# A change to a kernel

A Trainium2 kernel in raw Bass. Each change is traced through the code before it is run; then its result is given, and at the end why.

## The inputs

From the reference program:

~~~python
D_MODEL = 1024
BATCH = 1
SEQ = 256
DEPTH = 2
MIX_WIDTH = D_MODEL
N_MIX_GROUPS = 4
GROUP_WIDTH = MIX_WIDTH // N_MIX_GROUPS
HEAD_DIM = 64
N_HEADS_G = GROUP_WIDTH // HEAD_DIM
NORM_EPS = 1e-6
NEG_INF = -1e30
ROPE_THETA = 500000.0
ROPE_DIMS = HEAD_DIM // 4
RET_THETA = 10000.0
RET_CHUNK = 128
MOBA_BLOCK = 256
MOBA_TOPK = 3
SSM_D_INNER = GROUP_WIDTH
SSM_HEADDIM = 64
SSM_HEADS = SSM_D_INNER // SSM_HEADDIM
SSM_NGROUPS = 2
SSM_D_STATE = 128
SSM_CONV = 4
SSM_CHUNK = 256
SSM_CONV_CH = SSM_D_INNER + 2 * SSM_NGROUPS * SSM_D_STATE
NSA_CMP_BLOCK = 32
NSA_CMP_STRIDE = 16
NSA_CMP_HIDDEN = 256
NSA_SLC_BLOCK = 64
NSA_SLC_TOPK = 16
NSA_WINDOW = 512
NSA_FORCE_BONUS = 1e6
PEER_HEADS = 8
PEER_NKEYS = 128
PEER_EXPERTS = PEER_NKEYS * PEER_NKEYS
PEER_KEY_DIM = 128
PEER_TOPK = 16
PEER_TOKEN_BLOCK = 128
Q_BLOCK = 128
SEQ_MULTIPLE = 256
IN_COLS = sum(w for _, w in IN_SPLITS)
kernel_name = 'hybrid_ret_moba_ssd_nsa_peer'
_drawn_inputs = setup_inputs
def setup_inputs(seed: int = 0) -> dict:
    key = jax.random.key(seed)
    k = jax.random.split(key, 23)
    f32 = jnp.float32
    L = DEPTH
    def normal(kk, shape, scale):
        return scale * jax.random.normal(kk, shape, f32)
    def gain(kk, shape):
        return 1.0 + 0.05 * jax.random.normal(kk, shape, f32)
    flat_cmp = NSA_CMP_BLOCK * HEAD_DIM
    dt0 = jnp.exp(jax.random.uniform(k[7], (L, SSM_HEADS), f32, math.log(1e-3), math.log(1e-1)))
    return {
        'x': normal(k[0], (BATCH, SEQ, D_MODEL), 1.0),
        'norm_mix': gain(k[1], (L, D_MODEL)),
        'w_in': normal(k[2], (L, D_MODEL, IN_COLS), D_MODEL ** -0.5),
        'ret_norm': gain(k[3], (L, GROUP_WIDTH)),
        'ssm_conv_w': normal(k[4], (L, SSM_CONV, SSM_CONV_CH), SSM_CONV ** -0.5),
        'ssm_conv_b': normal(k[5], (L, SSM_CONV_CH), 0.02),
        'ssm_dt_bias': dt0 + jnp.log(-jnp.expm1(-dt0)),
        'ssm_a_log': jnp.log(jax.random.uniform(k[8], (L, SSM_HEADS), f32, 1.0, 16.0)),
        'ssm_d': gain(k[9], (L, SSM_HEADS)),
        'ssm_norm': gain(k[10], (L, SSM_D_INNER)),
        'nsa_pe_k': normal(k[11], (L, NSA_CMP_BLOCK, HEAD_DIM), 0.1),
        'nsa_w1_k': normal(k[12], (L, flat_cmp, NSA_CMP_HIDDEN), flat_cmp ** -0.5),
        'nsa_w2_k': normal(k[13], (L, NSA_CMP_HIDDEN, HEAD_DIM), NSA_CMP_HIDDEN ** -0.5),
        'nsa_pe_v': normal(k[14], (L, NSA_CMP_BLOCK, HEAD_DIM), 0.1),
        'nsa_w1_v': normal(k[15], (L, flat_cmp, NSA_CMP_HIDDEN), flat_cmp ** -0.5),
        'nsa_w2_v': normal(k[16], (L, NSA_CMP_HIDDEN, HEAD_DIM), NSA_CMP_HIDDEN ** -0.5),
        'w_out': normal(k[17], (L, MIX_WIDTH, D_MODEL), MIX_WIDTH ** -0.5),
        'norm_ffn': gain(k[18], (L, D_MODEL)),
        'peer_wq': normal(k[19], (L, D_MODEL, PEER_HEADS * 2 * PEER_KEY_DIM), D_MODEL ** -0.5),
        'peer_keys': normal(k[20], (L, PEER_HEADS, 2, PEER_NKEYS, PEER_KEY_DIM), PEER_KEY_DIM ** -0.5),
        'peer_u': normal(k[21], (L, PEER_EXPERTS, D_MODEL), D_MODEL ** -0.5),
        'peer_v': normal(k[22], (L, PEER_EXPERTS, D_MODEL), PEER_HEADS ** -0.5),
        'norm_final': gain(k[6], (D_MODEL,)),
    }
def setup_inputs(seed=0):
    import zlib
    import numpy as np
    out = dict(_drawn_inputs(seed))
    spreads = {}
    factors = {'nsa_pe_k': 4.192}
    for name, (base, spread) in spreads.items():
        noise = np.random.default_rng([zlib.crc32(name.encode()), seed]).standard_normal(out[name].shape)
        drawn = base * np.exp(spread * noise) if base else spread * noise
        out[name] = jnp.asarray(drawn.astype(out[name].dtype))
    for name, factor in factors.items():
        out[name] = (out[name] * factor).astype(out[name].dtype)
    return out
~~~

## The kernel

This version passes the check below. Parts that the changes do not touch are left out, as marked.

~~~python
from contextlib import ExitStack
import numpy as np
import concourse.bass as bass
from concourse import mybir
F32 = mybir.dt.float32
F32R = mybir.dt.float32r
F16 = mybir.dt.float16
U32 = mybir.dt.uint32
ALU = mybir.AluOpType
ACT = mybir.ActivationFunctionType
AX = mybir.AxisListType
P = 128
DEPTH, SEQ, D = 2, 256, 1024
TT = SEQ // P
DC = D // P
# ... lines 16 to 19 left out
CONV = 4
CMP_LEN, CMP_STRIDE = 32, 16
NCMP = (SEQ - CMP_LEN) // CMP_STRIDE + 1
# ... lines 23 to 29 left out
N_XBC, N_PROJ, N_OUT, N_WQ = 3, 18, 4, 8
OUT0 = N_PROJ
WQ0 = OUT0 + N_OUT
PROJ = [0, 1, 2, 3, 4, 5, 6, 11, 12, 13, 14, 15, 16, 17]
SPLIT = PROJ + [OUT0 + k for k in range(N_OUT)] + [WQ0 + k for k in range(N_WQ)]
KEY0 = 2 * (WQ0 + N_WQ)
N_KEYS = 2
U0 = KEY0 + N_KEYS
HK = KEYS // 2
# ... lines 39 to 57 left out
QT_BANK = (0, 1, 4, 5)
# ... lines 59 to 63 left out
CONSTS = {}
# ... lines 65 to 71 left out
PARAMS = {}
# ... lines 73 to 79 left out
def shape_constants():
    c = np.zeros((P, NCONST), np.float32)
    def put(name, a):
        lo, hi = CONSTS[name]
# ... lines 84 to 99 left out
        both = [np.concatenate([co, co], 1), np.concatenate([-si, si], 1)]
# ... lines 101 to 125 left out
class Signals:
    def __init__(self, sem):
        self.s_par = sem("s_par")
        self.landed = [sem(f"landed{i}") for i in range(SLOTS)]
        self.piece_done = sem("piece_done")
        self.mix_hi = sem("mix_hi")
        self.mix_used = sem("mix_used")
        self.mix_lo = sem("mix_lo")
# ... lines 134 to 138 left out
        self.hh_ready = sem("hh_ready")
        self.hl_ready = sem("hl_ready")
        self.sq_ready = sem("sq_ready")
        self.diag_ready = sem("diag_ready")
# ... lines 143 to 145 left out
        self.h_done = sem("h_done")
# ... lines 147 to 168 left out
        self.x_added = sem("x_added")
        self.qt_evac = sem("qt_evac")
        self.key_done = sem("key_done")
        self.key_evac = sem("key_evac")
# ... lines 173 to 176 left out
        self.o_ready = sem("o_ready")
        self.w_done = sem("w_done")
        self.w_used = sem("w_used")
# ... lines 180 to 185 stand in the diff
        def sb(name, shape, dt=F32):
            return ctx.enter_context(nc.sbuf_tensor(name, shape, dt))
# ... lines 188 to 196 left out
        id_in = ctx.enter_context(nc.semaphore("id_in"))
        p_sq = ctx.enter_context(nc.semaphore("p_sq"))
# ... lines 199 to 223 left out
        X = sb("X", [P, TT, D])
        WF = sb("WF", [P, D])
        ring = sb("ring", [P, SLOTS, PIECE])
        HX = sb("HX", [P, 2, DC, SEQ], F32R)
        HH, HL = HX[:, 0, :, :], HX[:, 1, :, :]
        WH = sb("WH", [P, 2, PIECE], F32R)
        WL = sb("WL", [P, 2, PIECE], F32R)
        G = sb("G", [P, KEYS, SEQ])
        CN = sb("CN", [P, NCONST])
        PR = sb("PR", [P, NPARAM])
        ones = sb("ones", [P, P])
        DG = sb("DG", [P, TT, P])
        NS = sb("NS", [P, 16])
        ssum = NS[:, 0:4].rearrange("p (t h) -> p t h", t=TT)
        mean, root, rs, nt = (NS[:, i:i + TT] for i in (4, 6, 8, 10))
# ... lines 239 to 244 left out
        PS = ctx.enter_context(nc.psum_tensor("PS", [P, 8, 512], F32))
        def cn(name, lo=0, hi=None):
            a, b = CONSTS[name]
            return CN[:, a + lo:(b if hi is None else a + hi)]
        def pr(name, lo=0, hi=None):
            a, b = PARAMS[name]
            return PR[:, a + lo:(b if hi is None else a + hi)]
        ident = cn("ident")
        Gf = G[:, :, :].rearrange("p e t -> p (e t)")
        used = [0]
        def region(width):
            lo = used[0]
# ... lines 257 to 260 left out
        XC = region(6 * SEQ).rearrange("p (b n) -> p b n", b=6)
# ... lines 262 to 275 left out
        BL = region(2 * CHUNKS * 32).rearrange("p (s j c) -> p s j c", s=2, j=CHUNKS)
# ... lines 277 to 284 left out
        def small(n):
            lo = _s[0]
            _s[0] += n
            assert _s[0] <= 256
            return SM[:, lo:lo + n]
# ... lines 290 to 299 left out
        rrs_ps, grs_ps = PS[:, 7, 0:8], PS[:, 7, 8:12]
        rvar, rrs, gnt, rroot, groot = (small(8) for _ in range(5))
# ... lines 302 to 307 stand in the diff
        EQ = late(0, 2048).rearrange("p (h k a) -> p h k a", h=HEADS, k=TOPK)
        EQ2 = late(2048, 2048).rearrange("p (h k a) -> p h k a", h=HEADS, k=TOPK)
# ... lines 310 to 328 left out
        GH, GL = HL[:, 0:SLOTS, :], HL[:, SLOTS:2 * SLOTS, :]
        bank = [PS[:, b, :] for b in range(8)]
        def h_part(k, c):
            return bank[H_BANK[k][c // 2]][:, c % 2 * SEQ:(c % 2 + 1) * SEQ]
        with nc.Block() as block:
            @block.sync
            def _(sp):
                for k in range(4):
                    t, h = k // 2, k % 2 * 512
                    sp.dma_start(X[:, t, h:h + 512], x_t[:, t, h:h + 512]).then_inc(x_in[k], 16)
                sp.dma_start(cn("ident"), consts[:, 0:P]).then_inc(id_in, 16)
                for layer in range(DEPTH):
# ... lines 341 to 347 stand in the diff
                            sp.wait_ge(last.vlo_ready, TILES - SLOTS + (s - V0) % SLOTS + 1)
                        sp.dma_start(ring[:, s, :], stream[layer, s]).then_inc(L.landed[s], 16)
                    if layer == 0:
                        sp.dma_start(CN[:, P:NCONST], consts[:, P:NCONST]).then_inc(cn_in, 16)
                        sp.dma_start(WF[:, :], w_last).then_inc(wf_in, 16)
                    with sp.Fori(1, U0 // SLOTS + 1) as r:
                        for s in range(SLOTS):
                            sp.wait_ge(L.piece_done, r * SLOTS + (s - SLOTS + 1))
                            sp.dma_start(ring[:, s, :], stream[layer, r * SLOTS + s]).then_inc(L.landed[s], 16)
                    for n in range(SLOTS * (U0 // SLOTS + 1), U0 + SLOTS):
                        sp.wait_ge(L.piece_done, n - SLOTS + 1)
                        sp.dma_start(ring[:, n % SLOTS, :], stream[layer, n]).then_inc(L.landed[n % SLOTS], 16)
                    with sp.Fori(0, TILES // SLOTS) as r:
                        for s in range(SLOTS):
                            sp.wait_ge(L.lo_ready, r * SLOTS + (s + 1))
                            n = U0 + SLOTS + s
                            sp.dma_start(ring[:, n % SLOTS, :], stream[layer, r * SLOTS + n]).then_inc(L.landed[n % SLOTS], 16)
                    with sp.Fori(0, TILES // SLOTS - 1) as r:
                        for s in range(SLOTS):
                            sp.wait_ge(L.vlo_ready, r * SLOTS + (s + 1))
                            n = V0 + SLOTS + s
                            sp.dma_start(ring[:, n % SLOTS, :], stream[layer, r * SLOTS + n]).then_inc(L.landed[n % SLOTS], 16)
                for t in range(TT):
                    sp.wait_ge(f_out, t + 1)
                    sp.dma_start(out_t[:, t, :], X[:, t, :]).then_inc(stored, 16)
                sp.wait_ge(wf_in, 16)
                sp.wait_ge(stored, 16 * TT)
            @block.gpsimd
            def _(pool):
                for layer in range(DEPTH):
                    L = signals[layer]
                    last = signals[layer - 1]
                    nc.gpsimd.memset(BL[:, :, :, NCMP:32], 0.0).then_inc(padded, 1)
                    nc.gpsimd.memset(HV[:, :, :, :, :], 0.0).then_inc(padded, 1)
                    def low(b, slot, done):
                        nc.gpsimd.tensor_tensor(WL[:, b, :], ring[:, slot, :], WH[:, b, :].bitcast(F32),
                                                ALU.subtract).then_inc(done, 1)
                    pieces = [slot_of(u, k) for u in SPLIT for k in range(2)]
                    for q, n in enumerate(pieces):
                        pool.wait_ge(L.mix_hi, q + 1)
                        if q >= 2:
                            pool.wait_ge(L.piece_done, pieces[q - 2] + 1)
                        elif layer > 0:
# ... lines 391 to 399 stand in the diff
                        low(k % 2, (U0 + k) % SLOTS, L.lo_ready)
                    with pool.Fori(1, TILES // SLOTS) as r:
                        for s in range(SLOTS):
                            pool.wait_ge(L.hi_ready, r * SLOTS + (s + 1))
                            pool.wait_ge(L.piece_done, r * SLOTS + (U0 + s - 1))
                            low(s % 2, (U0 + s) % SLOTS, L.lo_ready)
                    def low_g(s, tile, value):
                        pool.wait_ge(L.gh_ready, value)
                        nc.gpsimd.tensor_tensor(GL[:, s, :], G[:, tile, :], GH[:, s, :].bitcast(F32),
                                                ALU.subtract).then_inc(L.gl_ready, 1)
# ... lines 410 to 417 left out
            def _(pe):
                for layer in range(DEPTH):
                    L = signals[layer]
                    last = signals[layer - 1]
                    def piece(n):
                        pe.wait_ge(L.landed[n % SLOTS], 16 * (n // SLOTS + 1))
                        return ring[:, n % SLOTS, :]
# ... lines 425 to 436 stand in the diff
                    def parts(s):
                        return [W[:, s % 2, :].rearrange("p (c m) -> p c m", c=DC) for W in (WH, WL)]
                    def by_column(u, b, first=0):
                        for k in range(2):
                            q = 2 * SPLIT.index(u) + k
                            o = bank[b][:, k * SEQ:(k + 1) * SEQ]
                            wh, wl = parts(q)
                            pe.wait_ge(L.mix_hi, q + 1)
                            for i, c in enumerate(range(DC)):
                                if first and k == 0:
                                    pe.wait_ge(L.hl_ready, first - 1 + i + 1)
                                nc.tensor.matmul(o, wh[:, c, :], HH[:, c, :], start=(i == 0), stop=False)
                                mm = nc.tensor.matmul(o, wh[:, c, :], HL[:, c, :], start=False, stop=False)
                            mm.then_inc(L.mix_used, 1)
                            pe.wait_ge(L.mix_lo, q + 1)
                            for c in range(DC):
                                mm = nc.tensor.matmul(o, wl[:, c, :], HH[:, c, :], start=False, stop=(c == DC - 1))
                            mm.then_inc(L.piece_done, 1)
                    def by_token(u, b, k):
                        q = 2 * SPLIT.index(u) + k
                        wh, wl = [W[:, q % 2, :].rearrange("p (c m) -> p c m", c=DC // 2) for W in (WH, WL)]
                        def product(h, w, c, t):
                            return nc.tensor.matmul(bank[b][:, t * 256:(t + 1) * 256],
# ... lines 460 to 462 left out
                                                    skip_group_check=True)
                        pe.wait_ge(L.mix_hi, q + 1)
# ... lines 465 to 468 left out
                        mm.then_inc(L.mix_used, 1)
                        pe.wait_ge(L.mix_lo, q + 1)
# ... lines 471 to 473 left out
                        mm.then_inc(L.piece_done, 1)
# ... lines 475 to 524 left out
                        for h in range(NH):
                            pe.wait_ge(L.exp_done, 8 * g + 2 * h + 2)
                            turn([buf[:, h, i * P:(i + 1) * P] for i in range(3)])
# ... lines 528 to 534 stand in the diff
                        k = sets[0]
                        if k >= 2:
                            pe.wait_ge(L.tr_evac, k - 1)
                        for i, (c, t) in enumerate([(c, t) for c in cs for t in range(TT)]):
                            for e in range(2):
                                mm = nc.tensor.matmul(bank[2 + k % 2][HD * e:HD * e + HD, i * P:(i + 1) * P],
                                                      Y[:, t, c:c + HD], ident, start=True, stop=True,
# ... lines 542 to 554 left out
                    def compress(m):
# ... lines 556 to 564 left out
                        mm.then_inc(L.piece_done, 1)
# ... lines 566 to 669 left out
                    def m_turn(k, ready, n):
                        c = M_PAIRS[k][0]
                        pe.wait_ge(ready, n)
                        if k >= 2:
                            pe.wait_ge(L.hl_ready, DC + k - 1)
# ... lines 675 to 680 left out
                    def out_piece(k, h):
                        q = 2 * SPLIT.index(OUT0 + k) + h
                        wh, wl = [W[:, q % 2, :].rearrange("p (c n) -> p c n", c=2) for W in (WH, WL)]
                        c0 = M_PAIRS[k][0]
                        end = k == N_OUT - 1
                        def product(m, w, c, t):
                            return nc.tensor.matmul(bank[OUT_BANK[2 * t + h]], m[:, c0 + c, t * P:(t + 1) * P], w[:, c, :],
                                                    start=(k == 0 and c == 0 and m is HH and w is wh),
                                                    stop=(end and c == 1 and w is wl))
                        def uppers(t):
                            for c in range(2):
                                product(HH, wh, c, t)
                                mm = product(HL, wh, c, t)
                            return mm
                        def lowers(t):
                            product(HH, wl, 0, t)
                            return product(HH, wl, 1, t)
                        pe.wait_ge(L.mix_hi, q + 1)
                        if end and h == 1:
# ... lines 700 to 705 stand in the diff
                            uppers(0)
                            uppers(1).then_inc(L.mix_used, 1)
                            pe.wait_ge(L.mix_lo, q + 1)
                            lowers(0)
                            lowers(1).then_inc(L.piece_done, 1)
# ... lines 711 to 719 left out
                    pe.wait_ge(L.hl_ready, DC + 1)
# ... lines 721 to 724 left out
                    pe.wait_ge(L.hl_ready, DC + 2)
                    out_piece(1, 0)
                    m_turn(3, L.m_ready, 3)
                    out_piece(1, 1)
                    for k in (2, 3):
# ... lines 730 to 757 stand in the diff
                        for t in range(TT):
                            for quad in range(2):
                                if sets_k >= 4:
                                    pe.wait_ge(L.key_evac, sets_k - 3)
                                for i in range(4):
                                    b = quad * 4 + i
                                    mm = nc.tensor.matmul(bank[sets_k % 4][:, i * P:(i + 1) * P],
                                                          QT[:, 8 * kp + b, t * P:(t + 1) * P], w[:, b, :],
                                                          start=True, stop=True)
                                mm.then_inc(L.piece_done if t == TT - 1 and quad == 1 else L.key_done, 1)
                                sets_k += 1
                    def experts_in(s, ready):
                        o = bank[4 + s // 2][:, s % 2 * SEQ:(s % 2 + 1) * SEQ]
                        wh, wl = parts(s)
# ... lines 772 to 779 left out
                        mm.then_inc(L.piece_done, 1)
# ... lines 781 to 787 left out
                    def wide_in(s, ready):
                        wide(bank[WIDE_BANK[s]], *parts(s), (L.hi_ready, ready), (L.lo_ready, ready), L.hi_used)
                    def rounds_wide(lo, hi):
                        with pe.Fori(lo, hi) as r:
# ... lines 792 to 797 stand in the diff
                    pe.wait_ge(L.key_evac, 8)
                    pe.wait_ge(L.rt_ready, 3 * TT)
                    for k in range(3):
                        for t in range(TT):
                            o = bank[k][:, t * P:(t + 1) * P] if k < 2 else w_whole[:, t, :]
                            mm = nc.tensor.transpose(o, RT[:, t, k, :], ident)
# ... lines 804 to 823 left out
                    def experts_out(s, ready, first=False, last=False):
                        wh, wl = WH[:, s % 2, :], WL[:, s % 2, :]
# ... lines 826 to 874 left out
            def _(act):
# ... lines 876 to 882 left out
                for layer in range(DEPTH):
                    L = signals[layer]
                    last = signals[layer - 1]
# ... lines 886 to 890 left out
                    def upper(q):
                        n = slot_of(SPLIT[q // 2], q % 2)
                        act.wait_ge(*arrival(n))
                        if q >= 2:
                            act.wait_ge(L.mix_used, q - 1)
                            act.wait_ge(L.mix_lo, q - 1)
                        elif layer > 0:
                            act.wait_ge(last.hi_used, 2 * TILES - 1 + q)
                            act.wait_ge(last.vlo_ready, TILES - 1 + q)
                        nc.scalar.copy(WH[:, q % 2, :], ring[:, n % SLOTS, :]).then_inc(L.mix_hi, 1)
# ... lines 901 to 942 left out
                    def upper_h(k, weight, c):
                        act.wait_ge(L.h_done, DC // 2 * k + c // 2 + 1)
                        nc.scalar.mul(HH[:, c, :], h_part(k, c), pr(weight, c, c + 1)).then_inc(L.hh_ready, 1)
# ... lines 946 to 1021 left out
                    def taken_m(k):
# ... lines 1023 to 1025 left out
                        if norm_weight is None:
                            nc.scalar.copy(HH[:, c:c + 2, :], src).then_inc(L.hh_ready, 1)
                        else:
                            nc.scalar.mul(HH[:, c, :], src[:, 0, :], pr(norm_weight, 0, 1))
                            nc.scalar.mul(HH[:, c + 1, :], src[:, 1, :], pr(norm_weight, 1, 2)).then_inc(L.hh_ready, 1)
                    first_out = 2 * len(PROJ)
                    first_wq = first_out + 2 * N_OUT
                    taken_m(0)
                    upper(first_out + 1)
                    rough_root(rvar, rroot, L.g_var, g_rs, 1)
                    rough_root(gvar, groot[:, 0:4], L.g_var, g_rs, 2)
                    upper(first_out + 2)
                    taken_m(1)
                    upper(first_out + 3)
                    taken_m(2)
                    upper(first_out + 4)
# ... lines 1042 to 1057 stand in the diff
                        act.wait_ge(*arrival(U0 + k))
                        if k >= 2:
                            act.wait_ge(L.hi_used, k - 1)
                            act.wait_ge(L.lo_ready, k - 1)
                        else:
                            act.wait_ge(L.mix_used, 2 * len(SPLIT) - 1 + k)
                            act.wait_ge(L.mix_lo, 2 * len(SPLIT) - 1 + k)
# ... lines 1065 to 1071 left out
                    def high_v(r, s):
                        q, n = arrival(V0 + s)
                        act.wait_ge(q, r * 16 + n)
                        act.wait_ge(L.hi_used, r * SLOTS + (TILES + s - 1))
                        act.wait_ge(L.vlo_ready, r * SLOTS + (s - 1))
# ... lines 1077 to 1090 stand in the diff
                        nc.scalar.activation(acts, acts, ACT.Gelu).then_inc(L.gelu_done, 1)
                    def rounds_gelu(lo, hi):
                        with act.Fori(lo, hi) as r:
# ... lines 1094 to 1111 left out
                    def gelu_pair(q):
                        act.wait_ge(L.piece_done, U0 + HK + 2 * q + 2)
                        src = bank[4 + q % 2].rearrange("p (e n) -> p e n", e=2)
                        lo = HK + 2 * q
# ... lines 1116 to 1121 left out
                    def keep(g):
# ... lines 1123 to 1125 left out
                        nc.scalar.mul(G[:, n:TILES, 4 * g:4 * g + 4], w[:, n:TILES, :], 1 / W_SCALE).then_inc(L.w_used, 1)
# ... lines 1127 to 1178 left out
            def _(dve):
                nc.vector.memset(ones[:, :], 1.0).then_inc(s_ones, 1)
                n = [0]
                for layer in range(DEPTH):
                    L = signals[layer]
                    last = signals[layer - 1]
                    def step(ins):
                        n[0] += 1
                        ins.then_inc(dve_step, 1)
# ... lines 1188 to 1195 left out
                        step(V.tensor_tensor(t, r, r, ALU.mult))
                        step(V.scalar_tensor_tensor(out=t, in0=t, scalar=-0.5, in1=v, op0=ALU.mult, op1=ALU.mult))
                        return V.scalar_tensor_tensor(out=r, in0=t, scalar=1.5, in1=r, op0=ALU.add, op1=ALU.mult)
# ... lines 1199 to 1228 stand in the diff
                        src = bank[3 - k % 2].rearrange("p (c n) -> p c n", c=2)
                        if norm_weight is None:
                            V.tensor_tensor(HL[:, c:c + 2, :], src, HH[:, c:c + 2, :].bitcast(F32),
                                            ALU.subtract).then_inc(L.hl_ready, 1)
                        else:
                            for i in range(2):
                                ins = V.scalar_tensor_tensor(out=HL[:, c + i, :], in0=src[:, i, :],
                                                             scalar=pr(norm_weight, i, i + 1),
                                                             in1=HH[:, c + i, :].bitcast(F32), op0=ALU.mult,
                                                             op1=ALU.subtract)
                            ins.then_inc(L.hl_ready, 1)
# ... lines 1240 to 1255 left out
                    def masked(buf, first, hs):
                        for h in hs:
                            dve.wait_ge(L.sc_done, first + h + 1)
                            V.tensor_tensor(buf[:, h, :], bank[4 + h % 2][:, 0:384], cn("negq"), ALU.add).then_inc(L.sc_evac, 1)
                    def maxima(g, buf, first):
                        dve.wait_ge(L.sc_evac, first + NH)
# ... lines 1262 to 1270 left out
                    def nsa_factor(g, kind):
                        dve.wait_ge(L.exp_done, 8 * g + 8)
                        step(V.reciprocal(rinv[g], rsum[g]))
                        if kind is not None:
                            step(V.tensor_tensor(rinv[g].rearrange("p (t h) -> p t h", t=TT),
# ... lines 1276 to 1282 stand in the diff
                        step(nc.vector.tensor_copy(iota1, cn("iota", 0, P)))
                    conv = pr("conv_w", 0, 30)
                    step(V.tensor_scalar(conv, conv, 0.5, None, ALU.mult))
                    w = pr("conv_w").rearrange("p (b j) -> p b j", b=6)
                    for u in range(N_XBC):
                        dve.wait_ge(L.piece_done, 2 * u + 2)
                        src = bank[u % 2].rearrange("p (k n) -> p k n", k=2)
                        for k in range(2):
                            b = 2 * u + k
                            ins = V.tensor_scalar(XC[:, b, :], src[:, k, :], w[:, b, CONV - 1:CONV],
                                                  pr("conv_b", b, b + 1), ALU.mult, ALU.add)
                        step(ins)
                        for late in range(1, CONV):
                            for k in range(2):
                                b = 2 * u + k
                                ins = V.scalar_tensor_tensor(out=XC[:, b, late:SEQ], in0=src[:, k, 0:SEQ - late],
# ... lines 1299 to 1302 left out
                            else:
                                ins.then_inc(L.conv_ready, 1)
# ... lines 1305 to 1312 left out
                    for s, pe_name in enumerate(("pe_k", "pe_v")):
                        k2 = K2[:, s, :].rearrange("p (c j e) -> p e j c", e=2, j=CMP_STRIDE // 2)
                        for hi in range(2):
                            src = k2[:, 0, :, hi:hi + NCMP]
                            ins = V.tensor_tensor(BL[:, s, 8 * hi:8 * hi + 8, 0:NCMP], src,
# ... lines 1318 to 1320 left out
                    for u in range(N_XBC):
                        dve.wait_ge(conv_tanh, N_XBC * layer + u + 1)
                        ins = V.scalar_tensor_tensor(out=XC[:, 2 * u:2 * u + 2, :],
# ... lines 1324 to 1471 left out
                    dve.wait_ge(L.piece_done, 2 * WQ0 - 1)
                    add_x(0, 0, OUT_BANK[0])
# ... lines 1474 to 1487 stand in the diff
                    folds, spent = [0], [-FOLD_LEAD]
                    def spend(columns):
# ... lines 1490 to 1494 left out
                    def top16(rows, vals, idxs):
                        n = rows[0].shape[-1]
                        for r, v in zip(rows, vals):
                            ins = V.max(v[:, 0:8], r)
                        step(ins)
                        spend(len(rows) * (n + FIXED_COLUMNS))
                        for r, v, i in zip(rows, vals, idxs):
                            V.max_index(i[:, 0:8], v[:, 0:8], r)
                            ins = V.match_replace(r, v[:, 0:8], r, -3e38)
                            spend(2 * n + 3 * FIXED_COLUMNS)
                        step(ins)
                        for r, v in zip(rows, vals):
                            ins = V.max(v[:, 8:16], r)
                        step(ins)
                        spend(len(rows) * (n + FIXED_COLUMNS))
                        for r, v, i in zip(rows, vals, idxs):
                            ins = V.max_index(i[:, 8:16], v[:, 8:16], r)
                            spend(n + FIXED_COLUMNS)
                        step(ins)
                    for kp in range(N_KEYS):
                        for t in range(TT):
                            dve.wait_ge(L.key_evac, 4 * kp + 2 * t + 2)
# ... lines 1517 to 1568 left out
                    def one_hot(g):
                        for i in range(4):
# ... lines 1571 to 1573 left out
                            parts = PS[:, 2 + t // P, 0:2 * P].rearrange("p (a n) -> p a n", a=2)[:, :, t % P]
                            ins = V.scalar_tensor_tensor(out=O1[slot].rearrange("p (a n) -> p a n", a=2),
# ... lines 1576 to 1587 left out
                    def weigh_pair(q):
                        cut, lo = 4 * first_direct(q), HK + 2 * q
# ... lines 1590 to 1647 left out
    L, k, n = w.shape
    return w.reshape(L, DC, P, n // P, P).transpose(0, 3, 2, 1, 4).reshape(L, n // P, P, PIECE)
def by_token(w):
    L = w.shape[0]
    return w.reshape(L, 2, DC // 2, P, 256).transpose(0, 1, 3, 2, 4).reshape(L, 2, P, PIECE)
def lay_out(inp):
    f = {k: np.asarray(v) for k, v in inp.items()}
    L = DEPTH
# ... lines 1656 to 1686 left out
    def put(name, a):
        lo, hi = PARAMS[name]
# ... lines 1689 to 1704 left out
    last = np.broadcast_to(f["norm_final"].reshape(1, D), (P, D))
# ... lines 1706 to 1719 left out
~~~

## The check

Each version is built for the chip and then run in the instruction-level simulator with its race detector on. The run must end, and the outputs must be finite and agree with the reference within bounds. A version can fail by a data race, a semaphore race, a deadlock, NaN or inf, wrong values, a read of memory that it has not written, or a refusal by the build. The simulator fills memory that was never written with NaN and refuses most reads of bytes that still belong to an earlier tile.

## Change 1, to the kernel above

~~~diff
--- before.py
+++ after.py
@@ -180,6 +180,7 @@
         self.w_mul = sem("w_mul")
         self.pair_done = sem("pair_done")
         self.vlo_ready = sem("vlo_ready")
+        self.ht_scaled = sem("ht_scaled")
 def program(nc, x_t, stream, params, consts, w_last, out_t):
     ctx = ExitStack()
     with ctx:
@@ -302,6 +303,7 @@
         rbase = 64 * SEQ
         def late(lo, width):
             return Gf[:, rbase + lo:rbase + lo + width]
+        HX2 = Gf[:, 48 * SEQ:64 * SEQ].bitcast(F32R).rearrange("p (a c n) -> p a c n", a=2, c=DC)
         QT = late(0, 4096).rearrange("p (b n) -> p b n", b=16)
         S = late(4096, 4096).rearrange("p (t b n) -> p t b n", t=TT, b=16)
         CAND = [late(8192 + 2048 * t, 2048).rearrange("p (h n) -> p h n", h=HEADS) for t in range(TT)]
@@ -341,7 +343,7 @@
                     L = signals[layer]
                     last = signals[layer - 1]
                     if layer > 0:
-                        sp.wait_ge(last.hl_ready, 2 * DC + N_OUT)
+                        sp.wait_ge(last.hl_ready, 3 * DC + N_OUT)
                     sp.dma_start(PR[:, :], params[layer]).then_inc(L.s_par, 16)
                     for s in range(SLOTS):
                         if layer > 0:
@@ -391,9 +393,10 @@
                             pool.wait_ge(last.piece_done, PIECES - 1 + q)
                         if q == 0:
                             pool.wait_ge(L.diag_ready, TT)
-                        if n == 2 * WQ0:
-                            pool.wait_ge(L.diag_ready, 2 * TT)
                         low(q % 2, n % SLOTS, L.mix_lo)
+                    pool.wait_ge(L.piece_done, KEY0)
+                    pool.wait_ge(L.hl_ready, 3 * DC + N_OUT)
+                    nc.gpsimd.tensor_copy(HX[:, 1, :, :], HX2[:, 1, :, :].bitcast(F32)).then_inc(L.hl_ready, 1)
                     for k in range(SLOTS):
                         pool.wait_ge(L.hi_ready, k + 1)
                         pool.wait_ge(L.piece_done, U0 + k - 1 if k >= 2 else KEY0 + k - 1)
@@ -425,12 +428,14 @@
                     def spin(o, n):
                         for _ in range(n):
                             nc.tensor.matmul(o, ones[:, :], ones[:, :], start=True, stop=True)
-                    def h_turn(k):
-                        spin(h_part(k, 0)[:, 0:P], 9 if k else 11)
-                        pe.wait_ge(L.diag_ready, TT * (k + 1))
+                    def raw_turn(c, t):
+                        return nc.tensor.transpose(h_part(1, c)[:, t * P:(t + 1) * P], X[:, t, c * P:(c + 1) * P], ident)
+                    def h_turn():
+                        spin(h_part(0, 0)[:, 0:P], 11)
+                        pe.wait_ge(L.diag_ready, TT)
                         for c in range(DC):
                             for t in range(TT):
-                                o = h_part(k, c)[:, t * P:(t + 1) * P]
+                                o = h_part(0, c)[:, t * P:(t + 1) * P]
                                 mm = nc.tensor.matmul(o, X[:, t, c * P:(c + 1) * P], DG[:, t, :], start=True, stop=True)
                             if c % 2 == 1:
                                 mm.then_inc(L.h_done, 1)
@@ -528,7 +533,7 @@
                     if layer == 0:
                         pe.wait_ge(s_ones, 1)
                         spin(h_part(0, 0)[:, 0:P], 13)
-                    h_turn(0)
+                    h_turn()
                     for n in (0, 1, 2, 3, 4, 5):
                         project(n)
                     def turn_twice(cs):
@@ -700,6 +705,12 @@
                             uppers(0)
                             pe.wait_ge(L.mix_lo, q + 1)
                             lowers(0).then_inc(L.half_done, 1)
+                            pe.wait_ge(L.x_added, 2)
+                            for c in range(DC // 2):
+                                raw_turn(c, 0)
+                                mm = raw_turn(c, 1)
+                                if c % 2 == 1:
+                                    mm.then_inc(L.h_done, 1)
                             uppers(1).then_inc(L.mix_used, 1)
                             lowers(1).then_inc(L.piece_done, 1)
                         else:
@@ -730,28 +741,58 @@
                         pe.wait_ge(L.hl_ready, DC + k + 1)
                         out_piece(k, 0)
                         out_piece(k, 1)
-                    h_turn(1)
+                    pe.wait_ge(L.x_added, 3)
+                    for c in range(DC // 2, DC):
+                        raw_turn(c, 0)
+                    q0 = 2 * SPLIT.index(WQ0)
+                    def first_two(k, c):
+                        pe.wait_ge(L.hl_ready, DC + N_OUT + c + 1)
+                        return nc.tensor.matmul(bank[QT_BANK[k]], parts(q0 + k)[0][:, c, :], HX[:, :, c, :],
+                                                start=(c == 0), stop=False, skip_group_check=True)
+                    pe.wait_ge(L.mix_hi, q0 + 1)
+                    for c in range(3):
+                        first_two(0, c)
                     pe.wait_ge(L.x_added, 4)
-                    def wide(o, wh, wl, hi, lo, used, first=0):
+                    for c in range(DC // 2, DC):
+                        mm = raw_turn(c, 1)
+                        if c % 2 == 1:
+                            mm.then_inc(L.h_done, 1)
+                    pe.wait_ge(L.mix_hi, q0 + 2)
+                    for c in range(3):
+                        first_two(1, c)
+                    for c in range(3, DC):
+                        used = [first_two(k, c) for k in range(2)]
+                    for mm in used:
+                        mm.then_inc(L.mix_used, 1)
+                    def wide_low(o, wl, lo):
+                        pe.wait_ge(*lo)
+                        for c in range(DC):
+                            mm = nc.tensor.matmul(o[:, 0:SEQ], wl[:, c, :], HH[:, c, :], start=False,
+                                                  stop=(c == DC - 1), skip_group_check=True)
+                        mm.then_inc(L.piece_done, 1)
+                    def wide(o, wh, wl, hi, lo, used):
                         pe.wait_ge(*hi)
                         for c in range(DC):
-                            if first:
-                                pe.wait_ge(L.hl_ready, first + c)
                             mm = nc.tensor.matmul(o, wh[:, c, :], HX[:, :, c, :], start=(c == 0), stop=False,
                                                   skip_group_check=True)
                         mm.then_inc(used, 1)
-                        pe.wait_ge(*lo)
-                        for c in range(DC):
-                            mm = nc.tensor.matmul(o[:, 0:SEQ], wl[:, c, :], HH[:, c, :], start=False, stop=(c == DC - 1),
-                                                  skip_group_check=True)
-                        mm.then_inc(L.piece_done, 1)
-                    for k in range(2 * N_WQ):
+                        wide_low(o, wl, lo)
+                    for k in range(2):
+                        wide_low(bank[QT_BANK[k]], parts(q0 + k)[1], (L.mix_lo, q0 + k + 1))
+                    for k in range(2, 2 * N_WQ):
                         if k >= 4:
                             pe.wait_ge(L.qt_evac, k - 3)
-                        q = 2 * SPLIT.index(WQ0) + k
-                        wide(bank[QT_BANK[k % 4]], *parts(q), (L.mix_hi, q + 1), (L.mix_lo, q + 1), L.mix_used,
-                             first=(DC + N_OUT + 1 if k == 0 else 0))
+                        if k == 6:
+                            pe.wait_ge(L.qt_evac, 5)
+                            pe.wait_ge(L.diag_ready, 2 * TT)
+                            nc.tensor.matmul(bank[QT_BANK[0]][:, 0:SEQ], ones[:, :], DG[:, :, :].rearrange("p t n -> p (t n)"),
+                                             start=True, stop=True).then_inc(L.h_done, 1)
+                        if k == 8:
+                            pe.wait_ge(L.ht_scaled, 1)
+                        wide(bank[QT_BANK[k % 4]], *parts(q0 + k), (L.mix_hi, q0 + k + 1), (L.mix_lo, q0 + k + 1),
+                             L.mix_used)
                     pe.wait_ge(L.qt_evac, 2 * N_WQ)
+                    pe.wait_ge(L.hl_ready, 3 * DC + N_OUT)
                     sets_k = 0
                     for kp in range(N_KEYS):
                         w = piece(KEY0 + kp).rearrange("p (b n) -> p b n", b=8)
@@ -792,6 +833,8 @@
                             for s in range(SLOTS):
                                 pe.wait_ge(L.folded, r * SLOTS + (s - 3))
                                 wide_in(s, r * SLOTS + (s + 1))
+                    pe.wait_ge(L.hh_ready, 3 * DC + N_OUT + 1)
+                    pe.wait_ge(L.hl_ready, 3 * DC + N_OUT + 1)
                     for s in range(SLOTS):
                         wide_in(s, s + 1)
                     rounds_wide(1, TURN_ROUND)
@@ -1042,16 +1085,27 @@
                     taken_m(3)
                     for q in range(5, 2 * N_OUT + 1):
                         upper(first_out + q)
+                    for c in range(DC // 2):
+                        upper_h(1, "norm_ffn", c)
+                    upper(first_wq + 1)
+                    for c in range(DC // 2, DC):
+                        upper_h(1, "norm_ffn", c)
                     squares(0, 0, 1)
                     squares(1, 0, 2)
+                    upper(first_wq + 2)
                     squares(0, 1, 3)
                     squares(1, 1, 4)
+                    upper(first_wq + 3)
+                    upper(first_wq + 4)
                     rough_root(mean, root, L.var_ready, L.rs_ready, 2)
-                    upper(first_wq + 1)
-                    for c in range(DC):
-                        upper_h(1, "norm_ffn", c)
-                    for q in range(2, 2 * N_WQ):
+                    def upper_n(c):
+                        act.wait_ge(L.ht_scaled, c + 2)
+                        nc.scalar.copy(HX2[:, 0, c, :], h_part(1, c)).then_inc(L.hh_ready, 1)
+                    for q in range(5, 2 * N_WQ):
                         upper(first_wq + q)
+                        if q >= 9:
+                            upper_n(q - 9)
+                    upper_n(DC - 1)
                     def high(b, slot):
                         nc.scalar.copy(WH[:, b, :], ring[:, slot, :]).then_inc(L.hi_ready, 1)
                     def high_k(k):
@@ -1077,14 +1131,16 @@
                         high(s % 2, (U0 + s) % SLOTS)
                     for k in range(2):
                         high_k(k)
+                    act.wait_ge(L.diag_ready, 2 * TT)
                     for k in range(8):
                         kp, t, quad = k // 4, k // 2 % 2, k % 2
                         if k % 4 == 3:
                             act.wait_ge(L.piece_done, KEY0 + kp + 1)
                         else:
                             act.wait_ge(L.key_done, 3 * kp + k % 4 + 1)
-                        nc.scalar.copy(S[:, t, 8 * kp + 4 * quad:8 * kp + 4 * quad + 4, :],
-                                       bank[k % 4].rearrange("p (b n) -> p b n", b=4)).then_inc(L.key_evac, 1)
+                        nc.scalar.mul(S[:, t, 8 * kp + 4 * quad:8 * kp + 4 * quad + 4, :],
+                                      bank[k % 4].rearrange("p (b n) -> p b n", b=4),
+                                      rs[:, t:t + 1]).then_inc(L.key_evac, 1)
                     for k in (2, 3):
                         high_k(k)
                     def gelu_wide(acts):
@@ -1199,30 +1255,32 @@
                     def add_x(t, h, b):
                         V.tensor_tensor(X[:, t, h * 512:h * 512 + 512], X[:, t, h * 512:h * 512 + 512], bank[b],
                                         ALU.add).then_inc(L.x_added, 1)
-                    def norm(k, weight):
-                        if k == 1:
-                            dve.wait_ge(L.sq_ready, 4)
-                        elif layer > 0:
-                            dve.wait_ge(last.sq_ready, 8)
-                        else:
-                            dve.wait_ge(p_sq, 4)
-                            dve.wait_ge(id_in, 16)
+                    def variance(k):
                         V.scalar_tensor_tensor(out=mean, in0=ssum[:, :, 0], scalar=EPS, in1=ssum[:, :, 1], op0=ALU.add,
                                                op1=ALU.add).then_inc(L.var_ready, 1)
                         dve.wait_ge(L.var_ready, k + 1)
+                    def root_and_diagonal(k):
                         dve.wait_ge(L.rs_ready, k + 1)
                         step(V.reciprocal(rs, root))
                         step(newton(mean, rs, nt))
                         for t in range(TT):
                             V.tensor_scalar(DG[:, t, :], ident, rs[:, t:t + 1], None, ALU.mult).then_inc(L.diag_ready, 1)
-                        if k == 0:
-                            dve.wait_ge(L.s_par, 16)
+                    def lower_h(k, weight, c):
+                        dve.wait_ge(L.hh_ready, (DC + N_OUT) * k + c + 1)
+                        V.scalar_tensor_tensor(out=HL[:, c, :], in0=h_part(k, c), scalar=pr(weight, c, c + 1),
+                                               in1=HH[:, c, :].bitcast(F32), op0=ALU.mult,
+                                               op1=ALU.subtract).then_inc(L.hl_ready, 1)
+                    def norm_mix():
+                        if layer > 0:
+                            dve.wait_ge(last.sq_ready, 8)
+                        else:
+                            dve.wait_ge(p_sq, 4)
+                            dve.wait_ge(id_in, 16)
+                        variance(0)
+                        root_and_diagonal(0)
+                        dve.wait_ge(L.s_par, 16)
                         for c in range(DC):
-                            if c % 2 == 0:
-                                dve.wait_ge(L.hh_ready, (DC + N_OUT) * k + c + 2)
-                            V.scalar_tensor_tensor(out=HL[:, c, :], in0=h_part(k, c), scalar=pr(weight, c, c + 1),
-                                                   in1=HH[:, c, :].bitcast(F32), op0=ALU.mult,
-                                                   op1=ALU.subtract).then_inc(L.hl_ready, 1)
+                            lower_h(0, "norm_mix", c)
                     def lower_m(k):
                         c, norm_weight = M_PAIRS[k]
                         dve.wait_ge(L.hh_ready, DC + k + 1)
@@ -1276,7 +1334,7 @@
                                                  rinv[g].rearrange("p (t h) -> p t h", t=TT),
                                                  gate.rearrange("p (t k h) -> p t k h", t=TT, k=3)[:, :, kind, :],
                                                  ALU.mult))
-                    norm(0, "norm_mix")
+                    norm_mix()
                     if layer == 0:
                         dve.wait_ge(cn_in, 16)
                         nc.vector.tensor_copy(iota3[:, :, 0:IC], cn("iota").rearrange("p (a b) -> p a b", a=3))
@@ -1474,14 +1532,44 @@
                     add_x(1, 0, OUT_BANK[2])
                     dve.wait_ge(L.half_done, 1)
                     add_x(0, 1, OUT_BANK[1])
+                    for c in range(3):
+                        lower_h(1, "norm_ffn", c)
                     dve.wait_ge(L.piece_done, 2 * WQ0)
                     add_x(1, 1, OUT_BANK[3])
-                    norm(1, "norm_ffn")
+                    for c in range(3, DC):
+                        lower_h(1, "norm_ffn", c)
                     def halves(dst, b):
                         return V.tensor_reduce(dst, bank[b].rearrange("p (a n) -> p n a", a=2), AX.X, ALU.add)
-                    for k in range(2 * N_WQ):
+                    def query(k):
                         dve.wait_ge(L.piece_done, 2 * WQ0 + k + 1)
                         halves(QT[:, k, :], QT_BANK[k % 4]).then_inc(L.qt_evac, 1)
+                    def scale_h(c):
+                        V.scalar_tensor_tensor(out=h_part(1, c), in0=h_part(1, c), scalar=pr("norm_ffn", c, c + 1),
+                                               in1=DG[:, :, :].rearrange("p t n -> p (t n)"), op0=ALU.mult,
+                                               op1=ALU.mult).then_inc(L.ht_scaled, 1)
+                    def lower_n(c):
+                        dve.wait_ge(L.hh_ready, 2 * DC + N_OUT + c + 1)
+                        V.tensor_tensor(HX2[:, 1, c, :], h_part(1, c), HX2[:, 0, c, :].bitcast(F32),
+                                        ALU.subtract).then_inc(L.hl_ready, 1)
+                    for k in range(3):
+                        query(k)
+                    dve.wait_ge(L.sq_ready, 4)
+                    variance(1)
+                    query(3)
+                    root_and_diagonal(1)
+                    query(4)
+                    query(5)
+                    dve.wait_ge(L.h_done, DC + 1)
+                    V.tensor_copy(DG[:, :, :].rearrange("p t n -> p (t n)"),
+                                  bank[QT_BANK[0]][:, 0:SEQ]).then_inc(L.ht_scaled, 1)
+                    dve.wait_ge(L.ht_scaled, 1)
+                    for k in range(6, 2 * N_WQ):
+                        query(k)
+                        if k < 6 + DC:
+                            scale_h(k - 6)
+                        if k >= 8:
+                            lower_n(k - 8)
+                    V.tensor_copy(HX[:, 0, :, :], HX2[:, 0, :, :].bitcast(F32)).then_inc(L.hh_ready, 1)
                     def fold(k):
                         dve.wait_ge(L.piece_done, U0 + k + 1)
                         halves(G[:, k, :], WIDE_BANK[k % 4]).then_inc(L.folded, 1)
~~~

### Trace

1. Hunks in order.
- New semaphore `ht_scaled`.
- New view `HX2`, `G` rows 48 to 63, bitcast to `F32R`, shape [2, 8, 256].
- SP: the `PR` reload waits `last.hl_ready` 28 instead of 20.
- Pool: the `diag_ready` 4 wait goes; a copy `HX2[:,1]` to `HL` is added, incrementing `hl_ready`.
- PE: `raw_turn` transposes `X` into `h_part(1, c)`; `h_turn` keeps k=0 only.
- PE `out_piece(3,1)`: `raw_turn` c=0..3 after `x_added` 2.
- PE: `h_turn(1)` replaced by `raw_turn` c=4..7 and `first_two` into banks 0, 1; a broadcast matmul into bank 0 at k=6; new waits.
- PE: waits `hh_ready` 29 and `hl_ready` 29 before `wide_in`.
- ACT: `upper_h(1)` moved before `squares`; `upper_n` writes `HX2[:,0]`.
- ACT: `S` evacuation multiplies by `rs`.
- DVE: `norm` split; `lower_h` waits `hh_ready` at `12k + c + 1` for every c.
- DVE: `norm_mix()` call.
- DVE: `lower_h(1)` between the `add_x` calls; `scale_h`, `lower_n`, copies into `DG` and `HH`.

2. `lower_h(0, c)` against `upper_h(0, c)`. `h_part(k, c)` is `bank[H_BANK[k][c // 2]]`, half `c % 2`, so c=0 and c=1 share one bank on all 128 partitions. The old code waited on even c for `hh_ready >= c + 2`: both ACT reads of the bank finished before DVE read it. The new wait is `dve.wait_ge(L.hh_ready, (DC + N_OUT) * k + c + 1)`.
- c=0: DVE waits 1, met when `upper_h(0,0)` completes, and reads half 0.
- `upper_h(0,1)` waits only `h_done >= 0 + 0 + 1`, already met for c=0, and reads half 1 of the same bank. The ACT calls for k=0 are in left-out lines; the old wait shows that values 1 and 2 are these two instructions.
- Does anything hold `upper_h(0,1)` off `lower_h(0,0)`? `upper_h` has no `hl_ready` wait, and DVE does not wait for value 2 until c=1.
- c=1 waits 2: both ACT reads done, closed. c=4 waits 5 and meets `upper_h(0,5)`; c=6 waits 7 and meets `upper_h(0,7)`; c=7 waits 8, closed.
The Trainium skill, "PSUM — Partial Sum Buffer", states that a ScalarE read and a VectorE read in one bank and quadrant collide even at disjoint columns. Four unordered pairs therefore exist in the first norm of layer 0, a PSUM bank conflict. The same holds for k=1: c=0 waits 13, while `upper_h(1,1)` gives 14.

3. `raw_turn` inside `out_piece(3,1)`. It waits `x_added >= 2`, that is `add_x(0,0)` and `add_x(1,0)`, which write columns 0:512 of both t. c=0..3 read columns 0:512: closed. `add_x(0,1)` writes 512:1024, disjoint. The values of `H_BANK` and `OUT_BANK` are left out, so overlap of these targets with an open group cannot be settled. c=4..7, t=0 waits `x_added` 3; t=1 waits 4. Both match the DVE order.

4. `h_done` counts. k=0 gives 4; c=1, 3 give 5, 6; c=5, 7 at t=1 give 7, 8; the broadcast gives 9. `upper_h(1,c)` waits `4 + c//2 + 1`: 5 for c=0, 8 for c=7. DVE waits `DC + 1` = 9. All increments come from PE, whose matmuls complete in program order per the PSUM page cited in step 2.

5. Is there a cycle around `first_two`? `first_two(0, 0..2)` waits `hl_ready` 13..15, from `lower_h(1, 0..2)`. DVE reaches them after `add_x(0,1)`; they need `hh_ready` 13..15, which need `h_done` 5, 6, issued earlier on PE. ACT first passes `upper(first_wq)`, needing `mix_used` and `mix_lo` of piece `q0 - 2`, both earlier. `x_added` 4 needs `piece_done >= 2*WQ0` = 44 from `lowers(1)`, before `first_two`. `upper(first_wq + 1)` needs `mix_used` from `uppers(1)`, issued; then `upper_h(1,4)` needs `h_done` 7, which PE issues before its wait on `mix_hi q0+2`. No cycle forms. Whether banks 0 and 1 are `OUT_BANK[3]`, which `add_x(1,1)` may not have read yet at `first_two(0,0)`, rests on left-out constants.

6. Cycle around `root_and_diagonal(1)`. `rough_root` follows `upper(first_wq + 4)`, which waits `mix_used` and `mix_lo` at q0+3, that is PE k=2 and the Pool piece q0+2. Pool needs `piece_done` of k=0; k=2 has no `qt_evac` wait. `variance(1)` follows `query(2)`. `query(4)` needs PE k=4: `qt_evac` 1 and `mix_hi q0+5`, both available. k=5 needs `upper(first_wq+5)`, after `rough_root`. At k=6 `qt_evac` 5 and `diag_ready` 4 are both produced before `query(5)`. The chain advances.

7. Broadcast and `DG`. `ones` times `DG` [128, 256] puts `rs` per token on every partition; bank 0 was last read by `query(4)`, covered by `qt_evac` 5. DVE overwrites `DG` after `h_done` 9, so the matmul's read is complete. k=8 rewrites bank 0 after `ht_scaled` 1. `scale_h` follows `dve.wait_ge(L.ht_scaled, 1)`. Operands: fp32 write to PSUM, one PSUM tensor input, legal.

8. `scale_h`, `upper_n`, `lower_n`. Values: `scale_h(c)` at k=6+c gives `ht_scaled` c+2; `upper_n(c)` waits c+2 and gives `hh_ready` 21+c; `lower_n(c)` at k=8+c waits 21+c.
- `upper_n(0)` reads half 0 after `ht_scaled` 2. `scale_h(1)` writes half 1 of that bank after `query(7)`, which waits `piece_done` of k=7 only. `upper_n(0)` follows `upper(first_wq+9)`, waiting `mix_used` of k=7, which precedes that `piece_done`. Neither waits for the other: a second bank conflict, write against read.
- `lower_n(0)` waits 21 only, while `upper_n(1)` (22) reads the other half. `upper_n(1)` follows `upper(first_wq+10)`, which needs `mix_used` and `mix_lo` of k=8 and nothing from `lower_n(0)`: another unordered pair.

9. Copy back. DVE writes `HH` after `query(15)` waited `piece_done` 60 = `KEY0`, the last PE read of `HX`; `lower_n(7)` waited `hh_ready` 28, covering all of `HX2[:,0]`. Its increment makes 29. Pool waits `piece_done` 60 and `hl_ready` 28, then makes 29; PE waits both 29. The count is 8+4+8+8 = 28. PE's wait for 28 stands before the key matmuls into banks 0 to 3, after all `lower_n` reads. The last `PR` reader, `scale_h(7)`, precedes `lower_n(7)` on DVE, whose `hh_ready` 28 depends on `ht_scaled` 9, so SP's wait at 28 covers it. `fold` first writes `G` row 48 long after these copies; the `region` users of rows 48 to 63 are left out.

10. The removed Pool wait on `diag_ready` 4 guards no data of `low`, which touches `WL`, `WH` and `ring` under its own waits. ACT's `rs` read follows `diag_ready` 4, which follows the stepped `newton`. Queries are linear in the token's scale, so multiplying `S` by `rs[:, t]` with tokens on partitions restores the value.

11. Weighing. No deadlock or count mismatch appears in steps 4 to 9, and no SBUF is added. The missing order of step 2 holds on every schedule and is met first, at `lower_h(0, 0)` against `upper_h(0, 1)` in layer 0; the pairs of step 8 come later and are of the same kind. The `F32R` view of `G` leaves a small chance of a refusal at build, which the printed lines do not decide. The run is expected to fail by a PSUM bank conflict.

Verdict before the run: it fails with a data race (chance of passing: 10 in 100).

### Result

The version failed with a data race.

~~~text
PsumBankConflict: PSUM bank conflict (core 0): DVE READ(PS) and the earlier Activation READ(PS) both use PSUM bank 4, partitions 0-31, and nothing orders them: the earlier instruction is Activation instruction #10 and engine DVE is only synchronized with Activation instructions through #9.
Prior Instruction I-5886 : ACT Activation wait:S[h_done_0]>=1 out=[dt.float32r@HX_set+256:[[4096, 128], [1, 256]]] in=[dt.float32@PS_set+2304:[[4096, 128], [1, 256]], 0, dt.float32@PR_set+1:[[478, 128], [1, 1]], 0] func=ActivationFunctionType.Identity  update:S[hh_ready_0]++1
Current Instruction I-8490 : DVE TensorScalarPtr wait:S[hh_ready_0]>=1 out=[dt.float32r@HX_set+2048:[[4096, 128], [1, 256]]] in=[dt.float32@PS_set+2048:[[4096, 128], [1, 256]], dt.float32@PR_set:[[478, 128], [1, 1]], dt.float32@HX_set:[[4096, 128], [1, 256]]] op0=AluOpType.mult reverse0=False op1=AluOpType.subtract reverse1=False apply_transpose=False is_tensor_scalar_addr=False is_scalar_tensor_tensor=True is_tensor_tensor_scan=False negate_second_output=False  update:S[hl_ready_0]++1
~~~

## Trying a fix

Steps 2 and 8 found this. DVE I-8490 is `lower_h(0, 0)`, waiting `hh_ready_0` 1; ACT I-5886 is `upper_h(0, 1)` at offset 2304, bank 4. Each consumer must wait for both halves; step 8's pairs need this in `upper_n` and `lower_n` too.

~~~diff
--- before.py
+++ after.py
@@ -1100,5 +1100,5 @@
                     rough_root(mean, root, L.var_ready, L.rs_ready, 2)
                     def upper_n(c):
-                        act.wait_ge(L.ht_scaled, c + 2)
+                        act.wait_ge(L.ht_scaled, c // 2 * 2 + 3)
                         nc.scalar.copy(HX2[:, 0, c, :], h_part(1, c)).then_inc(L.hh_ready, 1)
                     for q in range(5, 2 * N_WQ):
@@ -1267,5 +1267,5 @@
                             V.tensor_scalar(DG[:, t, :], ident, rs[:, t:t + 1], None, ALU.mult).then_inc(L.diag_ready, 1)
                     def lower_h(k, weight, c):
-                        dve.wait_ge(L.hh_ready, (DC + N_OUT) * k + c + 1)
+                        dve.wait_ge(L.hh_ready, (DC + N_OUT) * k + c // 2 * 2 + 2)
                         V.scalar_tensor_tensor(out=HL[:, c, :], in0=h_part(k, c), scalar=pr(weight, c, c + 1),
                                                in1=HH[:, c, :].bitcast(F32), op0=ALU.mult,
@@ -1549,5 +1549,5 @@
                                                op1=ALU.mult).then_inc(L.ht_scaled, 1)
                     def lower_n(c):
-                        dve.wait_ge(L.hh_ready, 2 * DC + N_OUT + c + 1)
+                        dve.wait_ge(L.hh_ready, 2 * DC + N_OUT + c // 2 * 2 + 2)
                         V.tensor_tensor(HX2[:, 1, c, :], h_part(1, c), HX2[:, 0, c, :].bitcast(F32),
                                         ALU.subtract).then_inc(L.hl_ready, 1)
~~~

Both halves are now read or scaled before the other engine enters the bank. `lower_n(0)` waits 22 from `upper_n(1)`, whose `upper(first_wq + 10)` needs only k=8 work finished before `query(8)`; `lower_n(6)` waits 28, after `scale_h(7)`. No cycle appears and totals stay. Left-out `M_PAIRS`, `OUT_BANK`, `H_BANK` and the users of the `G` rows may still hide a second race, so passing is likely but not sure. Chance of passing: 66 in 100.

The patched version passed the check.

The run confirms that the patched version passes the check; it was not run on a chip. The patch cures the reported fault, because only even c waits longer in each of the three lines and each now covers the whole bank. It gives up the overlap of the two engines within one bank, and no more of the change. No run tested the `upper_n` and `lower_n` lines alone, so their need rests on step 8's reading.

## Why change 1 failed

The deciding rule comes from the Trainium skill, "PSUM — Partial Sum Buffer": two engines may not use one bank and quadrant at once, reads against reads and disjoint columns included. Before the change, `if c % 2 == 0` with a wait for `c + 2` kept DVE out of the bank until both ACT reads were done.

A chip would be harmed: that page reports `PSUM_COLLISION` and mostly wrong data for colliding readers, whenever the two reads overlap in time (not run).

The trace in hindsight. Step 2 decided it, naming the reported pair with the right wait values. Step 8's further pairs were not reported by a run, the failure coming earlier; the patched version orders them as well: `upper_n` waits for both halves to be scaled, and `lower_n` waits for both ACT reads. Steps 3 and 5 left `H_BANK` and `OUT_BANK` open, step 9 the users of `G` rows 48 to 63, step 2 the ACT calls for k=0, all left-out lines. The message confirms those calls; the patched version keeps the other lines, so the check raises nothing there. The build accepted the `F32R` view doubted in step 11.

To carry over. When a change makes a cross-engine wait finer, from one per pair of chunks to one per chunk, map each chunk to its PSUM bank and check that the other engine's next access to that bank and quadrant is also covered, even for two reads of disjoint columns.
